# A change to a kernel

A Trainium2 kernel in raw Bass. Each change is traced through the code before it is run; then its result is given, and at the end why.

## The inputs

From the reference program:

~~~python
D_MODEL = 1024
BATCH = 1
SEQ = 256
DEPTH = 1
MEM_LEN = 256
NORM_EPS = 1e-6
SSD_HEAD_DIM = 64
SSD_HEADS = D_MODEL // SSD_HEAD_DIM
SSD_INNER = SSD_HEADS * SSD_HEAD_DIM
SSD_GROUPS = 4
SSD_HEADS_PER_GROUP = SSD_HEADS // SSD_GROUPS
SSD_STATE = 128
SSD_CONV = 4
SSD_CHUNK = 128
SSD_CONV_CH = SSD_INNER + 2 * SSD_GROUPS * SSD_STATE
FOX_HEAD_DIM = 128
FOX_HEADS = D_MODEL // FOX_HEAD_DIM
FOX_INNER = FOX_HEADS * FOX_HEAD_DIM
Q_BLOCK = 128
N_BRANCH = 2
IN_SPLITS = (SSD_INNER, SSD_CONV_CH, SSD_HEADS, FOX_INNER, FOX_INNER, FOX_INNER, FOX_HEADS, N_BRANCH * D_MODEL)
IN_COLS = sum(IN_SPLITS)
X_HEADS = 4
X_HEAD_DIM = D_MODEL // X_HEADS
N_EXPERTS = 32
TOP_K = 4
D_EXPERT = D_MODEL
SWIGLU_ALPHA = 1.702
SWIGLU_LIMIT = 7.0
EXPERT_BLOCK = 128
kernel_name = 'hybrid_ssd_fox_moe_layer'
~~~

The reference program's inputs, by name, type and shape:

~~~text
x: float32 [1, 256, 1024]
mem: float32 [1, 256, 1024]
norm_mix_g: float32 [1, 1024]
w_in: float32 [1, 1024, 8216]
conv_w: float32 [1, 4, 2048]
conv_b: float32 [1, 2048]
dt_bias: float32 [1, 16]
a_log: float32 [1, 16]
d_skip: float32 [1, 16]
ssd_norm_g: float32 [1, 1024]
w_ssd_branch: float32 [1, 1024, 1024]
b_forget: float32 [1, 8]
w_fox_branch: float32 [1, 1024, 1024]
b_gates: float32 [1, 2, 1024]
w_out: float32 [1, 1024, 1024]
norm_cross_g: float32 [1, 1024]
norm_mem_g: float32 [1, 1024]
w_cross_q: float32 [1, 1024, 1024]
w_cross_kv: float32 [1, 1024, 2048]
w_cross_o: float32 [1, 1024, 1024]
norm_ffn_g: float32 [1, 1024]
w_router: float32 [1, 1024, 32]
b_router: float32 [1, 32]
w_expert_in: float32 [1, 32, 1024, 2048]
b_expert_in: float32 [1, 32, 2048]
w_expert_out: float32 [1, 32, 1024, 1024]
b_expert_out: float32 [1, 32, 1024]
norm_final_g: float32 [1024]
~~~

## The kernel

This version passes the check below. Parts that the changes do not touch are left out, as marked.

~~~python
from contextlib import ExitStack
import numpy as np
import concourse.bass as bass
from concourse import mybir
D = 1024
S = 256
P = 128
KT = D // P
TB = S // P
SSD_H, SSD_P = 16, 64
SSD_G = 4
FOX_H = 8
X_H, X_D = 4, 256
NE, TOPK = 32, 4
DE = 1024
SLOTS = 64
MAX_EXTRA = S // SLOTS - 1
MAX_ITEMS = NE + TOPK * S // SLOTS
NI = 64
# ... lines 20 to 22 left out
NO_SLOT = 4096.0
MASKED = -1e30
FOX_SCALE = 128 ** -0.5
X_SCALE = X_D ** -0.5
C_Z, C_XBC, C_DT, C_Q, C_K, C_V, C_F, C_G = 0, 1024, 3072, 3088, 4112, 5136, 6160, 6168
def layer_program(nc, x, mem, norm_mix_g, w_in, conv_w, conv_b, dt_bias, a_log, d_skip, ssd_norm_g,
# ... lines 29 to 33 left out
    AX = mybir.AxisListType
# ... lines 35 to 53 left out
    NU = len(units)
    ON_ACT = {"xbc", "z", "q", "gate", "cq"}
    BY_TOKEN = {"v", "cv"}
    def unit(name, n):
        return next(u for u, (a, b, _) in enumerate(units) if (a, b) == (name, n))
    def drained(u):
        act = units[u][0] in ON_ACT
        return act, sum((units[v][0] in ON_ACT) == act for v in range(u + 1))
# ... lines 62 to 66 left out
    with ExitStack() as ctx:
        def sb(name, shape, dt=f32):
            return ctx.enter_context(nc.sbuf_tensor(name, shape, dt))
        def sem(name):
            return ctx.enter_context(nc.semaphore(name))
        PAGE = 2048
# ... lines 73 to 76 left out
        def tiles(ap, n):
            return ap.rearrange("p (c t) -> p c t", c=n)
# ... lines 79 to 106 left out
        A_, B_, C_ = splits["A"], splits["B"], splits["C"]
        muT = tiles(page(20), KT)
        sq = tiles(page(21), KT)
        xtok = tiles(page(21), TB)
        uT = tiles(page(22), KT)
        hT = tiles(page(23), KT)
        def w_at(at, n):
            return page(12, n, at)
        xgs, xgT, glu, sig, lin, actT, ys = (w_at(512 * j, 512) for j in range(7))
        b2 = w_at(1024, 1024)
        sgT, sg = w_at(3584, 256), w_at(3840, 256)
        b1 = page(22)
        outsb = tiles(page(1), TB)
        late = sb("late", [P, PAGE])
        fmask = late[:, 0:384]
        c_g = late[:, 384:512]
        acT = late[0:24, 512:768]
# ... lines 124 to 129 stand in the diff
        ident = sb("ident", [P, P])
        tri = sb("tri", [P, 384])
        c_d = sb("c_d", [P, P])
        c_s = sb("c_s", [P, P])
# ... lines 134 to 148 stand in the diff
        mx = sb("mx", [P, 2, 2])
        rsum = sb("rsum", [P, 2, 2])
# ... lines 151 to 156 stand in the diff
        def table(n, rows=P):
            at = [next(table_at) for _ in range(n)][0]
            return page(20, 64 * n, at)[0:rows, :]
        def by_block(ap):
            return ap.rearrange("p (b n) -> p b n", b=TB)
        lg, em, msk, gt, posm = (by_block(table(1)) for _ in range(5))
        v8 = sb("v8", [P, TB, 8])
# ... lines 164 to 170 stand in the diff
        igate = by_block(table(2))
        sel, selb = table(2), table(1)
        meta = sb("meta", [1, NI + 1], i32)
        ps = ctx.enter_context(nc.psum_tensor("ps", [P, 8, 512], f32))
        CW, CB, G_MIX, G_CROSS, G_MEM, G_FFN, G_SSD, B_GATE = 0, 64, 80, 88, 96, 104, 112, 120
        ld_x, ld_mem, ld_prm, ld_small = sem("ld_x"), sem("ld_mem"), sem("ld_prm"), sem("ld_small")
        w_loaded = [sem("w_loaded0"), sem("w_loaded1")]
        w_hi_ready, w_lo_ready = sem("w_hi_ready"), sem("w_lo_ready")
        w_done = sem("w_done")
        a_hi_ready, a_lo_ready = sem("a_hi_ready"), sem("a_lo_ready")
        act_drained, dve_drained = sem("act_drained"), sem("dve_drained")
        consts, ld_skip, dsk_ready = sem("consts"), sem("ld_skip"), sem("dsk_ready")
        pool_chain, dve_chain, act_chain = sem("pool_chain"), sem("dve_chain"), sem("act_chain")
        prm_psum, prm_ready = sem("prm_psum"), sem("prm_ready")
        tr_psum, tr_copied, tr_squared = sem("tr_psum"), sem("tr_copied"), sem("tr_squared")
        squared = sem("squared")
        ms_psum, ms_root, st_ready, ms_rows, normed, normed_tiles = (sem("ms_psum"), sem("ms_root"), sem("st_ready"),
                                                       sem("ms_rows"), sem("normed"), sem("normed_tiles"))
# ... lines 189 to 200 left out
                                                  sem("f_rinv"), sem("f_norm"))
        pt_psum, pt_copied, fo_psum, yf_hi, yf_lo = (sem("pt_psum"), sem("pt_copied"), sem("fo_psum"),
                                                     sem("yf_hi"), sem("yf_lo"))
        gate_sig = sem("gate_sig")
        x_psum, x_max, x_exp, x_rinv, x_norm = (sem("x_psum"), sem("x_max"), sem("x_exp"),
                                                sem("x_rinv"), sem("x_norm"))
# ... lines 207 to 212 stand in the diff
            sem("cnt_psum"), sem("extra_ready"), sem("off_psum"), sem("posm_ready"),
            sem("ptr_psum"), sem("ptr_ready"))
        table_ready, item_psum, item_ready, meta_ready = (
            sem("table_ready"), sem("item_psum"), sem("item_ready"), sem("meta_ready"))
        ld_b = sem("ld_b")
        ld_g = sem("ld_g")
# ... lines 219 to 224 left out
        xg_psum, xg_copied, xgt_psum, xgt_ready = (sem("xg_psum"), sem("xg_copied"),
                                                   sem("xgt_psum"), sem("xgt_ready"))
        sgt_psum, sgt_ready, at_psum, at_ready = (sem("sgt_psum"), sem("sgt_ready"),
                                                  sem("at_psum"), sem("at_ready"))
        y_psum, y_ready = sem("y_psum"), sem("y_ready")
# ... lines 230 to 242 left out
        def _(sp_):
# ... lines 244 to 274 left out
            sp_.wait_ge(w_done, 2 * unit("cq", 3) + 2)
# ... lines 276 to 278 left out
            for u in range(unit("cv", 3), unit("co", 2)):
                load(u)
            sp_.wait_ge(xo_psum, X_H)
            load(unit("co", 2))
            chunk(0, 6)
            load(unit("co", 3))
            chunk(0, 7)
            for s in (1, 2):
                chunk(1, s)
            sp_.wait_ge(w_done, 2 * NU)
# ... lines 289 to 295 stand in the diff
                    sp_.wait_ge(e_used, 12 * i + (s + 2))
                    sp_.dma_start(e_slot(s, outside), e_chunk(i + 2, s)).then_inc((x_loaded if outside else e_loaded)[s], 16)
            def last_chunks(i):
                for s in range(XN, 12):
                    sp_.wait_ge(e_used, 12 * i + (s + 2))
                    sp_.dma_start(e_slot(s), e_chunk(i + 1, s)).then_inc(e_loaded[s], 16)
            with sp_.Fori(0, EARLY) as pair:
                first_chunks(2 * pair, False)
                last_chunks(2 * pair)
                first_chunks(2 * pair + 1, True)
# ... lines 306 to 312 left out
            sp_.wait_ge(e_used, 12 * (NE - 1) + 2)
            sp_.dma_start(gfin, norm_final_g.partition_broadcast(P)).then_inc(ld_g, 16)
# ... lines 315 to 327 left out
        def _(pool):
            done = [0]
            def link(ins):
                done[0] += 1
                ins.then_inc(pool_chain, 1)
                pool.wait_ge(pool_chain, done[0])
            nc.gpsimd.memset(ident[:, :], 0.0).then_inc(pool_chain, 1)
            nc.gpsimd.memset(tri[:, :], 1.0).then_inc(pool_chain, 1)
            nc.gpsimd.memset(fmask[:, :], 0.0).then_inc(pool_chain, 1)
            done[0] = 3
            pool.wait_ge(pool_chain, 3)
            nc.gpsimd.affine_select(out=ident[:, :], in_=ident[:, :], compare_op=ALU.not_equal, fill=1.0,
                                    base=0, pattern=[[-1, P]], channel_multiplier=1).then_inc(consts, 1)
            nc.gpsimd.memset(c_d[:, :], 1.0 / D).then_inc(consts, 1)
            nc.gpsimd.memset(eps[:, :], EPS).then_inc(consts, 1)
            for at in (0, 256):
                nc.gpsimd.affine_select(out=tri[:, at:at + P], in_=tri[:, at:at + P], compare_op=ALU.is_ge,
                                        fill=0.0, base=0, pattern=[[1, P]], channel_multiplier=-1).then_inc(consts, 1)
                nc.gpsimd.affine_select(out=fmask[:, at:at + P], in_=fmask[:, at:at + P], compare_op=ALU.is_ge,
                                        fill=MASKED, base=0, pattern=[[-1, P]], channel_multiplier=1).then_inc(consts, 1)
            nc.gpsimd.memset(c_g[:, :], 1.0 / 256).then_inc(consts, 1)
            nc.gpsimd.memset(c_s[:, :], -float(SLOTS)).then_inc(consts, 1)
            link(nc.gpsimd.iota(iotai[:, :, :], pattern=[[0, 2], [1, NI]], base=0, channel_multiplier=0))
            nc.gpsimd.tensor_copy(iota[:, :, :], iotai[:, :, :]).then_inc(consts, 1)
# ... lines 352 to 357 stand in the diff
            pool.dma_start(bdf[:, 16:24], b_forget[0].partition_broadcast(P)).then_inc(ld_small, 16)
            pool.dma_start(alog[:, :], a_log[0].partition_broadcast(P)).then_inc(ld_small, 16)
            pool.dma_start(brt[:, :], b_router[0].partition_broadcast(P)).then_inc(ld_small, 16)
# ... lines 361 to 371 stand in the diff
                nc.gpsimd.tensor_tensor(dm[h % 3], dm[h % 3], cbm[:, h // 4, :], ALU.mult).then_inc(s_mt, 1)
            for h in range(FOX_H):
                pool.wait_ge(f_rinv, h + 1)
                nc.gpsimd.tensor_scalar(ft[h % 2][:, 0:P], ft[h % 2][:, 0:P], rinv[:, h % 2, 0:1], None, ALU.mult).then_inc(f_norm, 1)
                nc.gpsimd.tensor_scalar(ft[h % 2][:, P:384], ft[h % 2][:, P:384], rinv[:, h % 2, 1:2], None, ALU.mult).then_inc(f_norm, 1)
            for h in range(X_H):
                pool.wait_ge(x_rinv, h + 1)
# ... lines 379 to 384 stand in the diff
            idn = ident[:, :]
            def transposes(src, n):
                for j in range(4):
                    if n:
                        pe.wait_ge(tr_copied, 4 * (n - 1) + j + 1)
                    for c in (2 * j, 2 * j + 1):
                        for tb in range(TB):
                            at = (c % 2) * S + tb * P
                            last = nc.tensor.transpose(ps[:, 4 + j, at:at + P], src[:, tb, c * P:(c + 1) * P], idn)
                    last.then_inc(tr_psum, 1)
            def mean_squares(squares, count):
                for tb in range(TB):
                    for c in range(KT):
                        if tb == 0 and c % 2 == 0:
                            pe.wait_ge(squares, count + c // 2 + 1)
                        last = mm(ps[:, 3, 508 + tb:509 + tb], sq[:, c, tb * P:(tb + 1) * P], c_d[:, 0:1],
                                  start=(c == 0), stop=(c == KT - 1))
                last.then_inc(ms_psum, 1)
            def inverse_rows(n):
                pe.wait_ge(st_ready, n + 1)
                for tb in range(TB):
                    last = mm(ps[:, 3, tb * P:(tb + 1) * P], st[:, tb:tb + 1].to_broadcast([P, P]), idn,
                              start=True, stop=True)
                last.then_inc(ms_rows, 1)
            def project(name, n, act, ready=None):
# ... lines 410 to 535 left out
            for g in range(SSD_G):
                for tb in range(TB):
                    at = (g % 2) * S + tb * P
# ... lines 539 to 579 left out
            for h in range(X_H + 1):
# ... lines 581 to 592 left out
                if h >= 1:
                    pe.wait_ge(x_norm, 2 * h)
                    for m in range(TB):
                        for b in range(TB):
                            at = m * S + b * P
# ... lines 598 to 600 left out
                if h < X_H:
                    project("cv", h, B_)
                if h >= 1:
                    pe.wait_ge(dve_drained, drained(unit("cv", y))[1])
                    pe.wait_ge(xpt_copied, y + 1)
                    if y >= 2:
                        pe.wait_ge(ox_lo, y - 1)
                    for j in range(2):
                        for m in range(TB):
                            last = mm(ps[:, 4 + y % 2, j * S:(j + 1) * S],
# ... lines 611 to 664 stand in the diff
            def gather(i1):
                pe.wait_ge(sel_ready, 2 * i1)
                for tb in range(TB):
                    for half in range(2):
                        last = mm(ps[64 * half:64 * (half + 1), 2, :], sel[:, 64 * tb:64 * (tb + 1)],
                                  xtok[:, tb, 512 * half:512 * (half + 1)], start=(tb == 0), stop=(tb == TB - 1))
                last.then_inc(xg_psum, 1)
            def gathered_transposes(i1):
                pe.wait_ge(xg_copied, i1)
                for m in range(4):
                    last = nc.tensor.transpose(ps[:, 2, m * P:(m + 1) * P], xgs[:, m * P:(m + 1) * P], idn)
                last.then_inc(xgt_psum, 1)
            def scatter(each=None):
                for tb in range(TB):
                    for half in range(2):
                        rows = slice(64 * half, 64 * (half + 1))
                        last = mm(ps[:, 4 + 2 * tb + half, :], sgT[rows, tb * P:(tb + 1) * P], ys[rows, :],
                                  start=False, stop=bool(each), skip_group_check=True)
# ... lines 683 to 691 stand in the diff
                pe.wait_ge(xgt_ready, i + 1)
                for s in range(8):
                    if s < XN:
                        pe.wait_ge((x_loaded if outside else e_loaded)[s], loads)
                    else:
                        pe.wait_ge(e_loaded[s], 16 * i + 16)
                    for b in range(2):
                        for half in range(2):
                            last = mm(ps[64 * half:64 * (half + 1), b, :], xg_cols[:, s % 4, s // 4, :],
                                      e_slot(s, outside)[:, b * DE + 512 * half:b * DE + 512 * (half + 1)],
# ... lines 702 to 742 left out
        def _(act):
            A = nc.scalar.activation
            done = [0]
            def link(ins):
                done[0] += 1
                ins.then_inc(act_chain, 1)
                act.wait_ge(act_chain, done[0])
# ... lines 750 to 772 left out
            def step(name, n):
                u = unit(name, n)
                split_weights(u + 1)
                if name not in ON_ACT:
                    return
                act.wait_ge(w_done, 2 * u + 2)
                bank = ps[:, u % PJ, :]
                two = bank.rearrange("p (a b) -> p a b", a=2)
                if name == "xbc":
                    ins = A(xb[:, 2 * n:2 * n + 2, 4:4 + S], two, ACT.Copy)
                elif name == "z":
                    ins = A(zs[:, 2 * n:2 * n + 2, :], two, ACT.Silu)
                elif name == "q":
                    ins = A(qT[:, 2 * n:2 * n + 2, :], two, ACT.Copy, scale=FOX_SCALE)
                elif name == "cq":
                    ins = A(qx[:, 2 * n:2 * n + 2, :], two, ACT.Copy, scale=X_SCALE)
                else:
                    for j in range(2):
                        c = 2 * n + j
                        ins = A(gate[:, c, :], bank[:, j * S:(j + 1) * S], ACT.Identity,
                                bias=prm[:, B_GATE + c:B_GATE + c + 1])
                ins.then_inc(act_drained, 1)
# ... lines 795 to 837 left out
            for h in range(1, FOX_H + 1):
# ... lines 839 to 854 left out
                A(C_[0][:, y, :], ps[:, 5, 0:S], ACT.Copy).then_inc(yf_hi, 1)
            act.wait_ge(act_drained, drained(unit("gate", 7))[1])
            A(gate[:, :, :], gate[:, :, :], ACT.Sigmoid).then_inc(gate_sig, 1)
            for n in range(4):
                step("ssd", n)
            act.wait_ge(w_done, 2 * unit("ssd", 3) + 2)
            for n in range(4):
                step("fox", n)
                act.wait_ge(merge_made, n + 1)
                A(A_[0][:, 2 * n:2 * n + 2, :], merged[:, 2 * n:2 * n + 2, :], ACT.Copy).then_inc(a_hi_ready, 1)
            split_act("mu", muT, B_, normed, 2, 0)
# ... lines 866 to 876 stand in the diff
            split_act("u2", uT, C_, normed_tiles, 4, 1)
            step("ck", 3)
            for n in range(4):
                step("cq", n)
            for h in range(X_H + 1):
                y = h - 1
                if h < X_H:
# ... lines 884 to 886 left out
                    for b in range(TB):
                        A(xp[h % 2][:, S * b:S * (b + 1)], ps[:, 6 + h % 2, S * b:S * (b + 1)], ACT.Exp,
                          bias=mx[:, h % 2, b:b + 1], accum_out=rsum[:, h % 2, b:b + 1]).then_inc(x_exp, 1)
                if h >= 1:
                    act.wait_ge(xpt_psum, y + 1)
                    if y >= 1:
                        act.wait_ge(xo_psum, y)
                    A(xPT, ps[:, 3, :], ACT.Copy).then_inc(xpt_copied, 1)
                if h < X_H:
                    step("cv", h)
# ... lines 897 to 915 stand in the diff
            gathered_copy(1)
            act.wait_ge(meta_ready, 1)
            n_items = act.value_load(meta[0:1, NI:NI + 1], min_val=NE, max_val=MAX_ITEMS)
            with act.Fori(0, n_items) as i:
                act.wait_ge(glu_ready, i + 1)
                A(sig, glu, ACT.Sigmoid, scale=ALPHA).then_inc(sig_ready, 1)
                gathered_copy(i + 2)
                act.wait_ge(sgt_psum, i + 1)
                A(sgT, ps[:, 3, 0:S], ACT.Copy).then_inc(sgt_ready, 1)
                act.wait_ge(at_psum, i + 1)
                A(actT, ps[:, 0, :], ACT.Copy).then_inc(at_ready, 1)
                act.wait_ge(y_psum, i + 1)
                A(ys, ps[:, 3, :], ACT.Copy).then_inc(y_ready, 1)
            for tb in range(TB):
                act.wait_ge(acc_done, tb + 1)
                A(outsb[:, tb, :], ps[:, 4 + 2 * tb:6 + 2 * tb, :].rearrange("p a b -> p (a b)"), ACT.Square,
                  accum_out=smal[:, tb, 2:3]).then_inc(f_sq, 1)
# ... lines 933 to 935 left out
        def _(dve):
            V_ = nc.vector
            done = [0]
            def link(ins):
                done[0] += 1
                ins.then_inc(dve_chain, 1)
                dve.wait_ge(dve_chain, done[0])
# ... lines 943 to 945 left out
            def split_act(name, src, dst, j):
                dve.wait_ge(a_hi_ready, SPLIT[name] + j + 1)
                pair = slice(2 * j, 2 * j + 2)
                V_.tensor_tensor(dst[1][:, pair, :], src[:, pair, :], dst[0][:, pair, :].bitcast(f32),
                                 ALU.subtract).then_inc(a_lo_ready, 1)
            def apply_norm(n, src, dst, gain, name=None, pair=None):
                dve.wait_ge(ms_rows, n + 1)
                for c in range(KT):
                    ins = V_.scalar_tensor_tensor(out=dst[:, c, :], in0=src[:, c, :],
                                                  scalar=prm[:, gain + c:gain + c + 1], in1=ps[:, 3, 0:S],
                                                  op0=ALU.mult, op1=ALU.mult)
                    if name and c % 2 == 1 and c < KT - 1:
                        ins.then_inc(normed_tiles, 1)
                        if c >= 3:
                            split_act(name, dst, pair, c // 2 - 1)
                ins.then_inc(normed, 1)
                if name:
                    dve.wait_ge(normed, n + 1)
                    V_.engine_nop().then_inc(normed_tiles, 1)
                    split_act(name, dst, pair, 2)
                    split_act(name, dst, pair, 3)
# ... lines 967 to 978 left out
            def step(name, n):
                u = unit(name, n)
                split_weights(u + 1)
                if name in ON_ACT:
                    return
                dve.wait_ge(w_done, 2 * u + 2)
                bank = ps[:, u % PJ, :]
                two = bank.rearrange("p (a b) -> p a b", a=2)
                pair = slice(2 * n, 2 * n + 2)
                if name == "k":
                    ins = V_.tensor_copy(kT[:, pair, :], two)
                elif name == "ck":
                    ins = V_.tensor_copy(kxT[:, pair, :], two)
                elif name == "v":
                    ins = V_.tensor_copy(V[:, :, 256 * n:256 * (n + 1)], two)
                elif name == "cv":
                    ins = V_.tensor_copy(Vx[:, :, 256 * n:256 * (n + 1)], two)
                elif name == "ssd":
                    ins = V_.tensor_tensor(merged[:, pair, :], two, gate[:, pair, :], ALU.mult)
                elif name == "fox":
                    link(V_.tensor_tensor(mtmp[:, pair, :], two, gate[:, 8 + 2 * n:10 + 2 * n, :], ALU.mult))
                    ins = V_.tensor_tensor(merged[:, pair, :], merged[:, pair, :], mtmp[:, pair, :], ALU.add)
                else:
                    ins = V_.tensor_tensor(hT[:, pair, :], hT[:, pair, :], two, ALU.add)
                ins.then_inc(dve_drained, 1)
                if name == "fox":
                    dve.wait_ge(dve_drained, drained(u)[1])
                    V_.engine_nop().then_inc(merge_made, 1)
# ... lines 1007 to 1158 left out
            for h in range(X_H + 1):
                if h < X_H:
                    dve.wait_ge(x_psum, h + 1)
                    V_.tensor_reduce(mx[:, h % 2, :], ps[:, 6 + h % 2, :].rearrange("p (a b) -> p a b", a=2), AX.X,
# ... lines 1163 to 1165 left out
                    step("cv", h)
                if h >= 1:
                    y = h - 1
                    dve.wait_ge(ox_hi, h)
                    V_.tensor_tensor(A_[1][:, 2 * y:2 * y + 2, :].rearrange("p a b -> p (a b)"), ps[:, 4 + y % 2, :],
                                     A_[0][:, 2 * y:2 * y + 2, :].rearrange("p a b -> p (a b)").bitcast(f32),
# ... lines 1172 to 1255 stand in the diff
                V_.tensor_scalar(glu, ps[:, 0, :], LIMIT, None, ALU.min).then_inc(glu_ready, 1)
                V_.tensor_scalar(lin, ps[:, 1, :], LIMIT, -LIMIT, ALU.min, ALU.max).then_inc(dve_chain, 1)
                dve.wait_ge(dve_chain, 2 * i + (done[0] + 1))
                V_.scalar_tensor_tensor(out=lin, in0=lin, scalar=1.0, in1=glu, op0=ALU.add, op1=ALU.mult).then_inc(dve_chain, 1)
                dve.wait_ge(dve_chain, 2 * i + (done[0] + 2))
                dve.wait_ge(sig_ready, i + 1)
                V_.tensor_tensor(lin, lin, sig, ALU.mult).then_inc(act_ready, 1)
# ... lines 1263 to 1265 left out
            for tb in range(TB):
                dve.wait_ge(f_root, tb + 1)
                V_.reciprocal(smal[:, tb, 1:2], smal[:, tb, 3:4]).then_inc(f_inverse, 1)
                dve.wait_ge(f_inverse, tb + 1)
                V_.scalar_tensor_tensor(out=outsb[:, tb, :], in0=ps[:, 4 + 2 * tb:6 + 2 * tb, :].rearrange("p a b -> p (a b)"),
                                        scalar=smal[:, tb, 1:2], in1=gfin, op0=ALU.mult, op1=ALU.mult).then_inc(out_ready, 1)
# ... lines 1272 to 1288 left out
~~~

## The check

Each version is built for the chip and then run in the instruction-level simulator with its race detector on. The run must end, and the outputs must be finite and agree with the reference within bounds. A version can fail by a data race, a semaphore race, a deadlock, NaN or inf, wrong values, a read of memory that it has not written, or a refusal by the build. The simulator fills memory that was never written with NaN and refuses most reads of bytes that still belong to an earlier tile.

## Change 1, to the kernel above

~~~diff
--- before.py
+++ after.py
@@ -124,6 +124,9 @@
         wdf = late[:, 768:960].rearrange("p (k n) -> p k n", k=KT)
         prow = late[:, 1024:1152]
         prow2 = late[0:16, 1152:1280]
+        raw, sp, af = (tiles(late[:, at:at + 48], TB) for at in (1280, 1328, 1376))
+        dt = tiles(late[:, 1424:1456], TB)
+        alog, dall = late[:, 1456:1472], late[:, 1472:1488]
         OUTSIDE = [late[:, :], page(18), page(19), page(16), page(17), page(14), page(15)]
         XN = len(OUTSIDE)
         gfin = late[:, 0:D]
@@ -134,15 +137,9 @@
         eps = sb("eps", [P, 1])
         prm = sb("prm", [P, 144])
         bdf = sb("bdf", [P, 24])
-        alog = sb("alog", [P, SSD_H])
         brt = sb("brt", [P, NE])
-        dall = sb("dall", [P, SSD_H])
         dsk = sb("dsk", [P, KT])
         wrt = sb("wrt", [P, KT, NE])
-        raw = sb("raw", [P, TB, 24])
-        sp = sb("sp", [P, TB, 24])
-        dt = sb("dt", [P, TB, SSD_H])
-        af = sb("af", [P, TB, 24])
         actok = sb("actok", [P, TB, 24])
         st = sb("st", [P, TB])
         gst = sb("gst", [P, TB, SSD_G])
@@ -151,6 +148,9 @@
         rinv = sb("rinv", [P, 2, 2])
         iota = sb("iota", [P, 2, NI])
         iotai = sb("iotai", [P, 2, NI], i32)
+        islot = sb("islot", [P, 2, NI])
+        ifurther = sb("ifurther", [NE, 2, NI])
+        fulls = sb("fulls", [NE, MAX_EXTRA])
         rowi = sb("rowi", [P, 1], i32)
         rowf = sb("rowf", [P, 1])
         table_at = iter(range(0, PAGE, 64))
@@ -164,7 +164,9 @@
         i8 = sb("i8", [P, TB, 8], u32)
         i8f = sb("i8f", [P, TB, 8])
         smal = sb("smal", [P, TB, 4])
-        posT, gtT = table(4, NE), table(4, NE)
+        chosen_at = table(4)
+        chosen = chosen_at.rearrange("p (b k e) -> p b k e", b=TB, k=TOPK)
+        posT, gtT, lgT = chosen_at[0:NE, :], table(4, NE), table(4, NE)
         ec = sb("ec", [NE, 8])
         pe1, pe2, pb2 = table(1, NE), table(1, NE), table(1, NE)
         ipos = by_block(table(2))
@@ -207,6 +209,8 @@
         xpt_psum, xpt_copied, xo_psum, ox_hi, ox_lo = (sem("xpt_psum"), sem("xpt_copied"),
                                                        sem("xo_psum"), sem("ox_hi"), sem("ox_lo"))
         tok_psum, tok_ready = sem("tok_psum"), sem("tok_ready")
+        wrt_ready, lgt_psum, lgt_ready, pos_psum, gt_ready = (
+            sem("wrt_ready"), sem("lgt_psum"), sem("lgt_ready"), sem("pos_psum"), sem("gt_ready"))
         lg_psum, lg_ready, top_ready, ex_ready, msk_ready = (
             sem("lg_psum"), sem("lg_ready"), sem("top_ready"), sem("ex_ready"), sem("msk_ready"))
         cnt_psum, extra_ready, off_psum, posm_ready, ptr_psum, ptr_ready = (
@@ -289,7 +293,6 @@
             for item, s in ((0, 10), (0, 11), (1, 3), (1, 4), (1, 5), (1, 6)):
                 chunk(item, s)
             sp_.dma_start(b2[0:NE, :], b_eout[0]).then_inc(ld_b, 16)
-            sp_.wait_ge(tok_psum, 4)
             sp_.dma_start(b1[0:NE, :], b_ein[0]).then_inc(ld_b, 16)
             def first_chunks(i, outside):
                 for s in range(XN):
@@ -352,6 +355,14 @@
             link(nc.gpsimd.iota(rowi[:, :], pattern=[[0, 1]], base=0, channel_multiplier=1))
             nc.gpsimd.tensor_copy(rowf[:, :], rowi[:, :]).then_inc(consts, 1)
             nc.gpsimd.memset(xb[:, :, 0:4], 0.0).then_inc(consts, 1)
+            pool.wait_ge(consts, 12)
+            nc.gpsimd.tensor_scalar(islot[:, :, :], iota[:, :, :], -NO_SLOT, None, ALU.add).then_inc(pool_chain, 1)
+            for b in range(2):
+                nc.gpsimd.tensor_scalar(ifurther[:, b, :], iota[0:NE, 0, :], float(b - NE), None, ALU.add).then_inc(pool_chain, 1)
+            for b in range(MAX_EXTRA):
+                nc.gpsimd.memset(fulls[:, b:b + 1], float(SLOTS * (b + 1))).then_inc(pool_chain, 1)
+            done[0] += 3 + MAX_EXTRA
+            pool.wait_ge(pool_chain, done[0])
             pool.dma_start(wdf[:, :, 0:16], win[:, C_DT:C_DT + 16].rearrange("(k p) n -> p k n", p=P)).then_inc(ld_small, 16)
             pool.dma_start(wdf[:, :, 16:24], win[:, C_F:C_F + 8].rearrange("(k p) n -> p k n", p=P)).then_inc(ld_small, 16)
             pool.dma_start(bdf[:, 0:16], dt_bias[0].partition_broadcast(P)).then_inc(ld_small, 16)
@@ -361,11 +372,15 @@
             pool.dma_start(dall[:, :], d_skip[0].partition_broadcast(P)).then_inc(ld_skip, 16)
             pool.dma_start(wrt[:, :, :], w_router[0].rearrange("(k p) n -> p k n", p=P)).then_inc(ld_small, 16)
             pool.wait_ge(ld_skip, 16)
-            pool.wait_ge(consts, 12)
             for j in range(2):
                 rows = slice(64 * j, 64 * (j + 1))
                 nc.gpsimd.tensor_copy(dsk[rows, :], dall[rows, j:SSD_H:2]).then_inc(dsk_ready, 1)
                 pool.wait_ge(dsk_ready, j + 1)
+            pool.wait_ge(ld_small, 16 * 7)
+            pool.wait_ge(prm_ready, 1)
+            nc.gpsimd.tensor_tensor(wrt[:, :, :], wrt[:, :, :],
+                                    prm[:, G_FFN:G_FFN + KT].unsqueeze(2).to_broadcast([P, KT, NE]),
+                                    ALU.mult).then_inc(wrt_ready, 1)
             pool.wait_ge(cb_ready, SSD_G)
             for h in range(SSD_H):
                 pool.wait_ge(s_exp, h + 1)
@@ -379,6 +394,9 @@
                 for b in range(TB):
                     t = xp[h % 2][:, S * b:S * (b + 1)]
                     nc.gpsimd.tensor_scalar(t, t, rinv[:, h % 2, b:b + 1], None, ALU.mult).then_inc(x_norm, 1)
+            pool.wait_ge(w_done, 2 * NU)
+            nc.gpsimd.memset(ys, 0.0).then_inc(y_ready, 1)
+            nc.gpsimd.memset(sgT, 0.0).then_inc(sgt_ready, 1)
         @block.tensor
         def _(pe):
             mm = nc.tensor.matmul
@@ -611,54 +629,81 @@
                                       Vx[:, m, (2 * y + j) * P:(2 * y + j + 1) * P],
                                       xPT[:, m * S:(m + 1) * S], start=(m == 0), stop=(m == TB - 1))
                     last.then_inc(xo_psum, 1)
+            def logits(n):
+                for c in (2 * n, 2 * n + 1):
+                    last = mm(ps[0:NE, 0, 0:S], wrt[:, c, :], hT[:, c, :], start=(c == 0), stop=(c == KT - 1))
+                return last
+            def pair_squares(n):
+                pe.wait_ge(squared, 4 + n + 1)
+                for c in (2 * n, 2 * n + 1):
+                    for tb in range(TB):
+                        last = mm(ps[:, 3, 508 + tb:509 + tb], sq[:, c, tb * P:(tb + 1) * P], c_d[:, 0:1],
+                                  start=(c == 0 and tb == 0), stop=(c == KT - 1), skip_group_check=True)
+                return last
+            def by_token(c):
+                for tb in range(TB):
+                    last = mm(ps[:, 4 + 2 * tb + c // 4, (c % 4) * P:(c % 4 + 1) * P],
+                              hT[:, c, tb * P:(tb + 1) * P], idn, start=(c % 4 == 0), stop=False,
+                              skip_group_check=True)
+                    if c % 4 == 3:
+                        last.then_inc(tok_psum, 1)
+            def pair(n):
+                pe.wait_ge(dve_drained, drained(unit("co", n))[1])
+                if n == 1:
+                    pe.wait_ge(wrt_ready, 1)
+                    logits(0)
+                if n >= 1:
+                    logits(n)
+                pair_squares(n)
+                by_token(2 * n)
+                by_token(2 * n + 1)
             project("co", 0, A_, (ox_lo, 0, 2))
-            for n in range(1, 4):
-                project("co", n, A_)
-            mean_squares(squared, 4)
-            inverse_rows(3)
-            pe.wait_ge(normed, 4)
-            for tb in range(TB):
-                for k in range(KT):
-                    last = mm(ps[:, 3, 256 + NE * tb:256 + NE * (tb + 1)], uT[:, k, tb * P:(tb + 1) * P], wrt[:, k, :],
-                              start=(k == 0), stop=(k == KT - 1))
+            project("co", 1, A_)
+            pair(0)
+            project("co", 2, A_)
+            pair(1)
+            project("co", 3, A_)
+            pair(2)
+            pe.wait_ge(dve_drained, drained(unit("co", 3))[1])
+            logits(3).then_inc(lgt_psum, 1)
+            pair_squares(3).then_inc(ms_psum, 1)
+            by_token(6)
+            pe.wait_ge(lgt_ready, 1)
+            for tb in range(TB):
+                last = nc.tensor.transpose(ps[:, 1, NE * tb:NE * (tb + 1)], lgT[:, tb * P:(tb + 1) * P], ident[0:NE, 0:NE])
             last.then_inc(lg_psum, 1)
-            for j in range(4):
-                tb, half = j // 2, j % 2
-                for c in range(4):
-                    last = nc.tensor.transpose(ps[:, 4 + j, c * P:(c + 1) * P],
-                                               uT[:, 4 * half + c, tb * P:(tb + 1) * P], idn)
-                last.then_inc(tok_psum, 1)
-            pe.wait_ge(msk_ready, TB)
+            by_token(7)
+            pe.wait_ge(msk_ready, 1)
+            mm(ps[0:NE, 2, 0:1], msk[:, 0, :], tri[:, P:P + 1], start=True, stop=False)
+            mm(ps[0:NE, 2, 0:1], msk[:, 1, :], tri[:, P:P + 1], start=False, stop=True).then_inc(cnt_psum, 1)
             mm(ps[:, 0, 0:NE], tri[:, 0:P], msk[:, 0, :], start=True, stop=True)
             mm(ps[:, 0, NE:2 * NE], tri[:, P:2 * P], msk[:, 0, :], start=True, stop=False)
-            mm(ps[:, 0, NE:2 * NE], tri[:, 0:P], msk[:, 1, :], start=False, stop=True)
-            mm(ps[0:NE, 0, 64:65], msk[:, 0, :], tri[:, P:P + 1], start=True, stop=False)
-            mm(ps[0:NE, 0, 64:65], msk[:, 1, :], tri[:, P:P + 1], start=False, stop=True).then_inc(cnt_psum, 1)
-            for j in range(4):
-                tb, half = j // 2, j % 2
-                pe.wait_ge(tok_ready, j + 1)
-                for c in range(4):
-                    mm(ps[:, 4 + j, c * P:(c + 1) * P], hT[:, 4 * half + c, tb * P:(tb + 1) * P], idn,
-                       start=(c == 0), stop=False, skip_group_check=True)
+            mm(ps[:, 0, NE:2 * NE], tri[:, 0:P], msk[:, 1, :], start=False, stop=True).then_inc(pos_psum, 1)
             pe.wait_ge(extra_ready, 1)
             mm(ps[0:NE, 1, 0:1], tri[0:NE, 0:NE], ec[:, 1:2], start=True, stop=True)
             mm(ps[0:1, 1, 1:2], tri[0:NE, P:P + 1], ec[:, 1:2], start=True, stop=True).then_inc(off_psum, 1)
             pe.wait_ge(posm_ready, 1)
             for tb in range(TB):
-                nc.tensor.transpose(ps[0:NE, 2, tb * P:(tb + 1) * P], posm[:, tb, :], idn)
-                last = nc.tensor.transpose(ps[0:NE, 2, S + tb * P:S + (tb + 1) * P], gt[:, tb, :], idn)
+                last = nc.tensor.transpose(ps[0:NE, 2, tb * P:(tb + 1) * P], posm[:, tb, :], idn)
+            last.then_inc(ptr_psum, 1)
+            pe.wait_ge(gt_ready, 1)
+            for tb in range(TB):
+                last = nc.tensor.transpose(ps[0:NE, 3, tb * P:(tb + 1) * P], gt[:, tb, :], idn)
             last.then_inc(ptr_psum, 1)
             pe.wait_ge(table_ready, 1)
+            pe.wait_ge(ptr_ready, 1)
+            for tb in range(TB):
+                mm(ps[:, 0, 128 + NI * tb:128 + NI * (tb + 1)], posT[:, tb * P:(tb + 1) * P], pe1[:, :], start=True, stop=False)
+                last = mm(ps[:, 0, 128 + NI * tb:128 + NI * (tb + 1)], c_s[0:NE, :], pb2[:, :], start=False, stop=True)
+            last.then_inc(item_psum, 1)
             pe.wait_ge(ptr_ready, 2)
             for tb in range(TB):
-                mm(ps[:, 0, 128 + NI * tb:128 + NI * (tb + 1)], posT[:, tb * P:(tb + 1) * P], pe1[:, :], start=True, stop=False)
-                mm(ps[:, 0, 128 + NI * tb:128 + NI * (tb + 1)], c_s[0:NE, :], pb2[:, :], start=False, stop=True)
-                mm(ps[:, 0, 256 + NI * tb:256 + NI * (tb + 1)], gtT[:, tb * P:(tb + 1) * P], pe1[:, :], start=True, stop=True)
-            mm(ps[0:1, 0, 384:384 + NI], rowf[0:NE, :], pe1[:, :], start=True, stop=True).then_inc(item_psum, 1)
+                mm(ps[:, 1, 256 + NI * tb:256 + NI * (tb + 1)], gtT[:, tb * P:(tb + 1) * P], pe1[:, :], start=True, stop=True)
+            mm(ps[0:1, 1, 384:384 + NI], rowf[0:NE, :], pe1[:, :], start=True, stop=True).then_inc(item_psum, 1)
             pe.wait_ge(ld_b, 32)
-            for j in range(4):
-                tb, half = j // 2, j % 2
-                mm(ps[:, 4 + j, :], gtT[:, tb * P:(tb + 1) * P], b2[0:NE, half * 512:(half + 1) * 512],
+            pe.wait_ge(tok_ready, 4)
+            def output_bias(j):
+                mm(ps[:, 4 + j, :], gtT[:, (j // 2) * P:(j // 2 + 1) * P], b2[0:NE, (j % 2) * 512:(j % 2 + 1) * 512],
                    start=False, stop=False, skip_group_check=True)
             xg_cols = xgT.rearrange("p (m a j) -> p m a j", m=4, a=2)
             at_cols = actT.rearrange("p (m a j) -> p m a j", m=4, a=2)
@@ -683,9 +728,13 @@
                     if each:
                         last.then_inc(each, 1)
                 return last
+            output_bias(0)
+            gather(1)
+            output_bias(1)
+            gathered_transposes(1)
+            output_bias(2)
+            output_bias(3)
             pe.wait_ge(item_ready, 2)
-            gather(1)
-            gathered_transposes(1)
             pe.wait_ge(meta_ready, 1)
             n_items = pe.value_load(meta[0:1, NI:NI + 1], min_val=NE, max_val=MAX_ITEMS)
             def item(i, outside, loads):
@@ -866,11 +915,11 @@
             step("ck", 0)
             for n in range(4):
                 step("out", n)
-            def norm_squares(name):
-                for n in range(4):
-                    act.wait_ge(dve_drained, drained(unit(name, n))[1])
-                    A(sq[:, 2 * n:2 * n + 2, :], hT[:, 2 * n:2 * n + 2, :], ACT.Square).then_inc(squared, 1)
-            norm_squares("out")
+            def pair_square(name, n):
+                act.wait_ge(dve_drained, drained(unit(name, n))[1])
+                A(sq[:, 2 * n:2 * n + 2, :], hT[:, 2 * n:2 * n + 2, :], ACT.Square).then_inc(squared, 1)
+            for n in range(4):
+                pair_square("out", n)
             step("ck", 1)
             root(2)
             step("ck", 2)
@@ -897,19 +946,27 @@
                 if h >= 1:
                     act.wait_ge(xo_psum, y + 1)
                     A(A_[0][:, 2 * y:2 * y + 2, :].rearrange("p a b -> p (a b)"), ps[:, 4 + y % 2, :], ACT.Copy).then_inc(ox_hi, 1)
+            step("co", 0)
             for n in range(4):
-                step("co", n)
-            norm_squares("co")
+                if n < 3:
+                    step("co", n + 1)
+                pair_square("co", n)
             root(3)
-            for j in range(4):
-                act.wait_ge(tok_psum, j + 1)
-                A(xtok[:, j // 2, 512 * (j % 2):512 * (j % 2 + 1)], ps[:, 4 + j, :], ACT.Copy).then_inc(tok_ready, 1)
+            def tokens(tb):
+                for half in range(2):
+                    act.wait_ge(tok_psum, 2 * half + 2)
+                    A(xtok[:, tb, 512 * half:512 * (half + 1)], ps[:, 4 + 2 * tb + half, :], ACT.Copy,
+                      scale=st[:, tb:tb + 1]).then_inc(tok_ready, 1)
+            act.wait_ge(st_ready, 4)
+            tokens(0)
             act.wait_ge(top_ready, 1)
             for tb in range(TB):
                 A(em[:, tb, :], lg[:, tb, :], ACT.Exp, bias=smal[:, tb, 0:1]).then_inc(ex_ready, 1)
+            tokens(1)
             act.wait_ge(ptr_psum, 1)
             A(posT[:, :], ps[0:NE, 2, 0:S], ACT.Copy).then_inc(ptr_ready, 1)
-            A(gtT[:, :], ps[0:NE, 2, S:2 * S], ACT.Copy).then_inc(ptr_ready, 1)
+            act.wait_ge(ptr_psum, 2)
+            A(gtT[:, :], ps[0:NE, 3, 0:S], ACT.Copy).then_inc(ptr_ready, 1)
             def gathered_copy(i1):
                 act.wait_ge(xg_psum, i1)
                 A(xgs, ps[:, 2, :], ACT.Copy).then_inc(xg_copied, 1)
@@ -1172,84 +1229,88 @@
                                      ALU.subtract).then_inc(ox_lo, 1)
             for n in range(4):
                 step("co", n)
+            dve.wait_ge(lgt_psum, 1)
+            V_.tensor_copy(lgT[:, :], ps[0:NE, 0, 0:S]).then_inc(lgt_ready, 1)
             inverse(3)
-            apply_norm(3, hT, uT, G_FFN)
             dve.wait_ge(lg_psum, 1)
-            for tb in range(TB):
-                last = V_.tensor_tensor(lg[:, tb, :], ps[:, 3, 256 + NE * tb:256 + NE * (tb + 1)], brt[:, :], ALU.add)
+            dve.wait_ge(st_ready, 4)
+            for tb in range(TB):
+                last = V_.scalar_tensor_tensor(out=lg[:, tb, :], in0=ps[:, 1, NE * tb:NE * (tb + 1)], scalar=st[:, tb:tb + 1],
+                                               in1=brt[:, :], op0=ALU.mult, op1=ALU.add)
             link(last)
             for tb in range(TB):
-                link(V_.max(v8[:, tb, :], lg[:, tb, :]))
-                link(V_.max_index(i8[:, tb, :], v8[:, tb, :], lg[:, tb, :]))
+                last = V_.max(v8[:, tb, :], lg[:, tb, :])
+            link(last)
             V_.tensor_scalar(smal[:, :, 0], v8[:, :, 0], -1.0, None, ALU.mult).then_inc(top_ready, 1)
+            for tb in range(TB):
+                last = V_.max_index(i8[:, tb, :], v8[:, tb, :], lg[:, tb, :])
+            link(last)
             link(V_.tensor_copy(i8f[:, :, :], i8[:, :, :]))
             for tb in range(TB):
-                link(V_.tensor_scalar(msk[:, tb, :], iota[:, 0, 0:NE], i8f[:, tb, 0:1], None, ALU.is_equal))
-                for k in range(1, TOPK):
-                    ins = V_.scalar_tensor_tensor(out=msk[:, tb, :], in0=iota[:, 0, 0:NE], scalar=i8f[:, tb, k:k + 1],
-                                                  in1=msk[:, tb, :], op0=ALU.is_equal, op1=ALU.add)
-                    if k < TOPK - 1:
-                        link(ins)
-                ins.then_inc(msk_ready, 1)
-            dve.wait_ge(msk_ready, 2)
+                last = V_.tensor_tensor(chosen[:, tb, :, :], iota[:, 0, 0:NE].unsqueeze(1).to_broadcast([P, TOPK, NE]),
+                                        i8f[:, tb, 0:TOPK].unsqueeze(2).to_broadcast([P, TOPK, NE]), ALU.is_equal)
+            link(last)
+            for tb in range(TB):
+                last = V_.tensor_reduce(msk[:, tb, :], chosen[:, tb, :, :].rearrange("p k e -> p e k"), AX.X, ALU.add)
+            last.then_inc(msk_ready, 1)
+            dve.wait_ge(cnt_psum, 1)
+            link(V_.tensor_copy(ec[:, 0:1], ps[0:NE, 2, 0:1]))
+            V_.scalar_tensor_tensor(out=ec[:, 4:4 + MAX_EXTRA], in0=fulls[:, :], scalar=ec[:, 0:1], in1=tri[0:NE, P:P + MAX_EXTRA],
+                                    op0=ALU.is_lt, op1=ALU.mult, accum_out=ec[:, 1:2]).then_inc(extra_ready, 1)
+            dve.wait_ge(pos_psum, 1)
+            dve.wait_ge(msk_ready, 1)
+            V_.scalar_tensor_tensor(out=posm[:, :, :], in0=msk[:, :, :], scalar=-(NO_SLOT + 1.0),
+                                    in1=ps[:, 0, 0:2 * NE].rearrange("p (a b) -> p a b", a=2),
+                                    op0=ALU.mult, op1=ALU.add).then_inc(posm_ready, 1)
             dve.wait_ge(ex_ready, 2)
             for tb in range(TB):
-                link(V_.scalar_tensor_tensor(out=gt[:, tb, :], in0=em[:, tb, :], scalar=1.0, in1=msk[:, tb, :],
-                                             op0=ALU.mult, op1=ALU.mult, accum_out=smal[:, tb, 1:2]))
+                last = V_.scalar_tensor_tensor(out=gt[:, tb, :], in0=em[:, tb, :], scalar=1.0, in1=msk[:, tb, :],
+                                               op0=ALU.mult, op1=ALU.mult, accum_out=smal[:, tb, 1:2])
+            link(last)
             link(V_.reciprocal(smal[:, :, 1], smal[:, :, 1]))
             for tb in range(TB):
-                V_.tensor_scalar(gt[:, tb, :], gt[:, tb, :], smal[:, tb, 1:2], None, ALU.mult)
-            link(V_.tensor_scalar(posm[:, :, :], msk[:, :, :], -(NO_SLOT + 1.0), NO_SLOT, ALU.mult, ALU.add))
-            dve.wait_ge(cnt_psum, 1)
-            V_.tensor_tensor(posm[:, :, :], posm[:, :, :], ps[:, 0, 0:2 * NE].rearrange("p (a b) -> p a b", a=2),
-                             ALU.add).then_inc(posm_ready, 1)
-            link(V_.tensor_copy(ec[:, 0:1], ps[0:NE, 0, 64:65]))
-            link(V_.tensor_scalar(ec[:, 1:2], ec[:, 0:1], float(SLOTS), None, ALU.is_gt))
-            for b in range(2, MAX_EXTRA + 1):
-                ins = V_.scalar_tensor_tensor(out=ec[:, 1:2], in0=ec[:, 0:1], scalar=float(SLOTS * b), in1=ec[:, 1:2],
-                                              op0=ALU.is_gt, op1=ALU.add)
-                if b < MAX_EXTRA:
-                    link(ins)
-            ins.then_inc(extra_ready, 1)
+                last = V_.tensor_scalar(gt[:, tb, :], gt[:, tb, :], smal[:, tb, 1:2], None, ALU.mult)
+            last.then_inc(gt_ready, 1)
             dve.wait_ge(extra_ready, 1)
             dve.wait_ge(off_psum, 1)
-            link(V_.tensor_scalar(ec[:, 3:4], ps[0:NE, 1, 0:1], float(NE), None, ALU.add))
-            link(V_.tensor_tensor(ec[:, 2:3], ec[:, 3:4], ec[:, 1:2], ALU.subtract))
-            link(V_.tensor_scalar(ec[:, 4:5], ec[:, 2:3], -1.0, None, ALU.add))
-            link(V_.tensor_scalar(pe2[:, :], iota[0:NE, 0, :], ec[:, 3:4], None, ALU.is_lt))
-            link(V_.scalar_tensor_tensor(out=pe2[:, :], in0=iota[0:NE, 0, :], scalar=ec[:, 2:3], in1=pe2[:, :],
+            V_.tensor_copy(ec[:, 3:4], ps[0:NE, 1, 0:1])
+            link(V_.tensor_tensor(ec[:, 2:3], ps[0:NE, 1, 0:1], ec[:, 1:2], ALU.subtract))
+            link(V_.tensor_scalar(pe2[:, :], ifurther[:, 0, :], ec[:, 3:4], None, ALU.is_lt))
+            link(V_.scalar_tensor_tensor(out=pe2[:, :], in0=ifurther[:, 0, :], scalar=ec[:, 2:3], in1=pe2[:, :],
                                          op0=ALU.is_ge, op1=ALU.mult))
-            V_.scalar_tensor_tensor(out=pb2[:, :], in0=iota[0:NE, 0, :], scalar=ec[:, 4:5], in1=pe2[:, :],
+            V_.scalar_tensor_tensor(out=pb2[:, :], in0=ifurther[:, 1, :], scalar=ec[:, 2:3], in1=pe2[:, :],
                                     op0=ALU.subtract, op1=ALU.mult)
+            V_.tensor_tensor(pe1[:, :], pe2[:, :], ident[0:NE, 0:NI], ALU.add).then_inc(table_ready, 1)
             V_.tensor_scalar(meta[0:1, NI:NI + 1], ps[0:1, 1, 1:2], float(NE), None, ALU.add)
-            V_.tensor_tensor(pe1[:, :], pe2[:, :], ident[0:NE, 0:NI], ALU.add).then_inc(table_ready, 1)
             dve.wait_ge(item_psum, 1)
             V_.tensor_copy(ipos[:, :, :], ps[:, 0, 128:256].rearrange("p (a b) -> p a b", a=2)).then_inc(item_ready, 1)
-            V_.tensor_copy(igate[:, :, :], ps[:, 0, 256:384].rearrange("p (a b) -> p a b", a=2)).then_inc(item_ready, 1)
-            V_.tensor_copy(meta[0:1, 0:NI], ps[0:1, 0, 384:384 + NI]).then_inc(meta_ready, 1)
-            dve.wait_ge(meta_ready, 1)
-            dve.wait_ge(w_done, 2 * NU)
+            dve.wait_ge(item_ready, 1)
             dve.wait_ge(table_ready, 1)
             def selection(i, i1):
                 for tb in range(TB):
-                    V_.tensor_scalar(sel[:, 64 * tb:64 * (tb + 1)], iota[:, 0, :], ipos[:, tb, bass.ds(i, 1)], None,
+                    V_.tensor_scalar(sel[:, 64 * tb:64 * (tb + 1)], islot[:, 0, :], ipos[:, tb, bass.ds(i, 1)], None,
                                      ALU.is_equal).then_inc(sel_ready, 1)
             def bias_row(i):
                 V_.tensor_copy(selb[0:NE, :], pe1[:, bass.ds(i, 1)].to_broadcast([NE, SLOTS])).then_inc(selb_ready, 1)
             def gathered_columns(i1):
                 dve.wait_ge(xgt_psum, i1)
-                V_.tensor_copy(xgT, ps[:, 2, :]).then_inc(xgt_ready, 1)
+                V_.tensor_tensor(xgT.rearrange("p (m a j) -> p m a j", m=4, a=2),
+                                 ps[:, 2, :].rearrange("p (m a j) -> p m a j", m=4, a=2),
+                                 prm[:, G_FFN:G_FFN + KT].rearrange("p (a m) -> p m a", a=2).unsqueeze(3).to_broadcast([P, 4, 2, SLOTS]),
+                                 ALU.mult).then_inc(xgt_ready, 1)
             selection(0, 1)
             bias_row(0)
-            V_.memset(ys, 0.0).then_inc(y_ready, 1)
-            V_.memset(sgT, 0.0).then_inc(sgt_ready, 1)
+            dve.wait_ge(item_psum, 2)
+            V_.tensor_copy(igate[:, :, :], ps[:, 1, 256:384].rearrange("p (a b) -> p a b", a=2)).then_inc(item_ready, 1)
+            V_.tensor_copy(meta[0:1, 0:NI], ps[0:1, 1, 384:384 + NI]).then_inc(meta_ready, 1)
+            dve.wait_ge(meta_ready, 1)
             gathered_columns(1)
             n_items = dve.value_load(meta[0:1, NI:NI + 1], min_val=NE, max_val=MAX_ITEMS)
             with dve.Fori(0, n_items) as i:
                 dve.wait_ge(xg_psum, i + 1)
                 selection(i + 1, i + 2)
                 for tb in range(TB):
-                    V_.tensor_scalar(sg[:, P * tb:P * (tb + 1)], iota[:, :, :].rearrange("p a b -> p (a b)"),
+                    V_.tensor_scalar(sg[:, P * tb:P * (tb + 1)], islot[:, :, :].rearrange("p a b -> p (a b)"),
                                      ipos[:, tb, bass.ds(i, 1)], igate[:, tb, bass.ds(i, 1)],
                                      ALU.is_equal, ALU.mult).then_inc(sg_ready, 1)
                 dve.wait_ge(h_psum, i + 1)
~~~

### Trace

1. Inventory, in diff order.
- `raw`, `sp`, `af`, `dt`, `alog`, `dall` move into `late` columns 1280 to 1488.
- New SBUF: `islot`, `ifurther`, `fulls`. `posT` shares `chosen_at`; `lgT` is a new table.
- New semaphores: `wrt_ready`, `lgt_psum`, `lgt_ready`, `pos_psum`, `gt_ready`.
- SP drops `tok_psum` 4 before loading `b1`.
- Pool builds the offset constants, scales `wrt` by the gain, and clears `ys` and `sgT`.
- PE interleaves logits (bank 0), squares (bank 3) and token blocks (banks 4-7) with "co". Counts go to bank 2, positions to bank 0, offsets to bank 1, gate transposes to bank 3, item gates and expert ids to bank 1.
- ACT interleaves squares and scales `xtok` by `st`.
- DVE rewrites routing, moves the `meta` count below `table_ready`, and applies the gain in `gathered_columns`.

2. Space and aliasing. `prow2` ends at 1280; three 48-column views end at 1424, `dt` at 1456, `alog` at 1472, `dall` at 1488, all below 2048. Removed separate buffers: 16+16+48+48+32+48 = 208 floats. Added: 128+128+3 = 259, so growth is 204 bytes a partition. Tables: 5+4+4+4+3+2+2+2+1 = 27 of 32 slots. `chosen` needs 2·4·32 = 256 columns, and `table(4)` has 256.

3. Pool counts. `consts` collects ident, c_d, eps, four selects, c_g, c_s, iota, rowf and xb: 12, so the earlier wait is reachable. `pool_chain` stands at 5 after two links; six additions match `3 + MAX_EXTRA` with MAX_EXTRA = 3. `ld_small` gets wdf twice, bdf twice, alog, brt and wrt: 7, matching `16 * 7`. The producer of `prm_ready` is left out.

4. Does dropping `tok_psum` expose `uT` under `b1`? The MoE normalisation no longer writes `uT`. Its last printed use is the "u2" split, which feeds "cq"; SP has passed `sp_.wait_ge(w_done, 2 * NU)`. That wait protects the page.

5. Interleaving. Assume `PJ` is 3 (its line is left out) and 60 units: co0 to co3 use banks 2, 0, 1, 2. `pair(0)` makes no logits. `pair(1)` waits for co1 to drain, then opens bank 0 with c=0. Co2 uses bank 1 and co3 bank 2, so the open logits sum is undisturbed. Bank 3 starts only at c=0, tb=0; column 509 then finds its bit clear and overwrites, as the Trainium skill's page on PSUM describes. Four squares reach `squared` 8.

6. Can that order deadlock? ACT's `step("co", 1)` prepares co2 before square 0; square 1 follows preparation of co3. PE has run co0 and co1 before `pair(0)`, and co2 before `pair(1)`. `tokens(0)` needs `tok_psum` 4, from `by_token(7)`, which depends on `lgt_ready`. DVE posts that before `inverse(3)`. No cycle appears in these lines. `xtok` overwrites `sq` only after `st_ready` 4, which follows the last squares matmul through `ms_psum` and `root(3)`.

7. Numbers. A chosen token at rank r gives -4097 + (r+1) = r-4096; `islot` is j-4096, so they match at j=r after subtracting 64 per further block. An unchosen token is at least -192, away from -4096 to -4033. Extra blocks come from 64, 128, 192 below the count, summed by `accum_out`. `tri[0:NE, P:P + 3]` is all ones. The further range is shifted by 32 on both sides; pb2 becomes iota-31-(offset-extra), as before. The logits receive gain through `wrt`, then `st` and bias. Gain on `xgT` uses channel tile 4a+m, matching `(a m)`. Values agree.

8. Operands. `posm`, `lg` and `xgT` each take one PSUM tensor input, on DVE. Pool touches only SBUF. The broadcast gain has three free dimensions.

9. Bank reuse during counting. PE writes counts in bank 2 and increments `cnt_psum`, then writes bank 0 while DVE reads bank 2. Offsets in bank 1 wait for `extra_ready`; DVE has finished reading transposed logits there before `msk`. Transposes into bank 2 wait for `posm_ready`, later than the count copy. Gate transposes into bank 3 wait for `gt_ready`, and DVE had waited for `ex_ready`, later than `root(3)`. These are ordered.

10. Who still reads bank 1 when item gates enter it? DVE has
`V_.tensor_tensor(pe1[:, :], ...).then_inc(table_ready, 1)` and, after it,
`V_.tensor_scalar(meta[0:1, NI:NI + 1], ps[0:1, 1, 1:2], float(NE), ...)`.
The latter increments nothing. PE waits `table_ready` 1 and `ptr_ready` 1, writes bank 0 columns 128-255, waits `ptr_ready` 2, then writes `ps[:, 1, 256 + NI * tb:...]` and `ps[0:1, 1, 384:...]`. `table_ready` marks completion of `pe1`, before the meta read. `ptr_ready` 2 is ACT's `gtT` copy, dependent on `gt_ready`, earlier still on DVE. `item_psum` points from PE to DVE and is waited for after the meta read, so it does not hold PE.

11. Is this a conflict although columns differ? The read is at partition 0, bank 1, column 1; the writes cover quadrant 0 of bank 1. The skill's PSUM page says TensorE write with VectorE read on one bank × quadrant collides even at disjoint columns, and asks for guarding by bank. Before the change the meta read stood ahead of `pe1` and its `table_ready`, and the late matmuls all went to bank 0. Both protections are gone. Four bank-0 matmuls stand between, so overlap in time is not certain; ordering is still absent.

12. Remaining places. `ipos` reads bank 0 after `item_psum` 1 while PE writes bank 1. `igate` and meta ids read bank 1 after `item_psum` 2, and PE's items wait for `meta_ready`. Gather in bank 2 follows `ptr_ready`. Output bias waits for `tok_ready` 4. DVE's dropped `w_done` wait covered `ys` and `sgT`, now cleared by Pool behind the same value; `xgT` follows `xgt_psum`, behind PE's projections. Pool and ACT both increment `sgt_ready` and `y_ready`; the deciding loop lines are left out, so no fault rests on them.

13. Weighing. Arithmetic, counts, space and progress hold as printed. The one fault found is the unordered pair in bank 1: DVE's meta count read against PE's item gate writes. It exists on every run as a missing order, but disjoint bytes and a likely time gap mean only a bank-level view flags it. The forecast is a data race of the PSUM bank kind, with real doubt.

Verdict before the run: it fails with a data race (chance of passing: 40 in 100).

### Result

The version failed with a data race.

~~~text
PsumBankConflict: PSUM bank conflict (core 0): PE WRITE(ps) and the earlier DVE READ(ps) both use PSUM bank 1, partitions 0-31, and nothing orders them: the earlier instruction is DVE instruction #460 and engine PE is only synchronized with DVE instructions through #459.
Prior Instruction I-6475 : DVE TensorScalarPtr out=[dt.int32@meta_set+64:[[65, 1], [1, 1]]] in=[dt.float32@ps_set+513:[[4096, 1], [1, 1]], 32] op0=AluOpType.add reverse0=False op1=AluOpType.bypass reverse1=False apply_transpose=False is_tensor_scalar_addr=False is_scalar_tensor_tensor=False is_tensor_tensor_scan=False negate_second_output=False 
Current Instruction I-4532 :  PE Matmult wait:S[ptr_ready]>=2 out=[dt.float32@ps_set+768:[[4096, 128], [1, 64]]] in=[dt.float32@arena_set+42048:[[49152, 32], [1, 64]], dt.float32@arena_set+41536:[[49152, 32], [1, 128]]] start_tensor_calc=True stop_tensor_calc=True tile_size=(32, 128) tile_position=(0, 0) 
~~~

## Trying a fix

Steps 10 and 11 found this fault: DVE instruction #460 is the `meta` count read at `ps_set+513`, the PE matmul waiting for `ptr_ready` 2 writes from `ps_set+768`, and the PE's knowledge ends at #459, the `pe1` add that posts `table_ready`.

~~~diff
--- before.py
+++ after.py
@@ -1281,6 +1281,6 @@
             V_.scalar_tensor_tensor(out=pb2[:, :], in0=ifurther[:, 1, :], scalar=ec[:, 2:3], in1=pe2[:, :],
                                     op0=ALU.subtract, op1=ALU.mult)
+            V_.tensor_scalar(meta[0:1, NI:NI + 1], ps[0:1, 1, 1:2], float(NE), None, ALU.add)
             V_.tensor_tensor(pe1[:, :], pe2[:, :], ident[0:NE, 0:NI], ALU.add).then_inc(table_ready, 1)
-            V_.tensor_scalar(meta[0:1, NI:NI + 1], ps[0:1, 1, 1:2], float(NE), None, ALU.add)
             dve.wait_ge(item_psum, 1)
             V_.tensor_copy(ipos[:, :, :], ps[:, 0, 128:256].rearrange("p (a b) -> p a b", a=2)).then_inc(item_ready, 1)
~~~

With the `meta` read ahead of the `pe1` add, the `table_ready` wait that PE already performs before the item matmuls also covers the last DVE read of bank 1 from the offset stage. No semaphore count, buffer or value changes, and the read still follows `off_psum`. The remaining risk is a second fault that the first one hid, perhaps in the shared `y_ready` or `sgt_ready` increments, whose loop lines are left out. A pass is the likelier outcome. Chance of passing: 82 in 100.

The patched version passed the check.

The pass confirms that the reordered `meta` read closes the bank 1 conflict in the simulator; the patched version was not run on a chip. The patch cures the fault. It adds no wait. It takes back only one detail of the change, the place of the `meta` read behind the `pe1` add, and keeps the rest, the item gates in bank 1 included. The forecast's doubt about `y_ready` and `sgt_ready` rested on left-out loop lines, and this run shows no fault there. The printed lines show no other place to mend.

## Why change 1 failed

The deciding rule, in the message and on the Trainium skill's PSUM page, is one bank and quadrant, whatever the columns. Before the change the `meta` read stood ahead of the `pe1` add, and the item matmuls went to bank 0.

On a chip the pair would raise `PSUM_COLLISION` if it overlapped, possibly with wrong read data. Whether it overlaps after four matmuls is not run.

The trace in hindsight. The forecast before the run was right. Steps 10 and 11 decided it and hold: they found the `meta` read after `table_ready`, the later writes into bank 1, and both lost protections. The count of four intervening bank 0 matmuls holds too.

Step 5 rested on a guess about `PJ` and 60 units, whose lines are left out, and steps 3 and 12 left unseen lines open.

The patched version passed with only the order of the `meta` read and the `pe1` add changed. For this simulator run, that settles the doubts about the "co" interleaving, the `sgt_ready` and `y_ready` increments, and the remaining bank reuse.

To carry over. When matmuls are moved to another PSUM bank, or a PSUM read is moved behind the instruction that signals PE, list every earlier read or write of that bank and quadrant by another engine. Check that an increment on that access, or on a later compute instruction or drain of its queue, reaches a wait before the write, directly or through other engines, even when the columns differ.
